# A change to a kernel

A Trainium2 kernel in raw Bass. Each change is traced through the code before it is run; then its result is given, and at the end why.

## The inputs

From the reference program:

~~~python
D_MODEL = 1024
BATCH = 1
SEQ = 512
DEPTH = 1
CHUNK = 64
HEAD_DIM = 64
CONV_GROUPS = 8
CONV_DIM = CONV_GROUPS * HEAD_DIM
RWKV_HEADS = 8
RWKV_DIM = RWKV_HEADS * HEAD_DIM
MIX_DIM = CONV_DIM + RWKV_DIM
CONV_K = 3
DECAY_RANK = 64
ICLR_RANK = 64
GATE_RANK = 160
D_FF = 2816
RWKV_COLS = 3 * RWKV_DIM + DECAY_RANK + ICLR_RANK + GATE_RANK
IN_COLS = 3 * CONV_DIM + RWKV_COLS
RMS_EPS = 1e-6
GN_EPS = HEAD_DIM * 1e-5
DEPTH_2 = 2
Q_BLOCK = 128
EPS = 1e-6
GLA_HEADS = 4
GLA_DK = 64
GLA_DV = 128
GLA_RANK = 16
GLA_TAU = 16.0
DSA_HEADS = 4
DSA_HD = 128
IDX_HEADS = 8
IDX_HD = 64
TOPK_MAX = 256
DIFF_HEADS = 4
DIFF_HD = 64
BR_W = 512
N_BRANCH = 3
N_IN = int(sum(SIZES))
SPLIT_AT = [int(s) for s in np.cumsum(SIZES)[:-1]]
F32 = jnp.float32
_drawn_inputs = setup_inputs
def setup_inputs(seed=0):
    out = dict(first_inputs(seed))
    for name, value in second_inputs(seed + 1).items():
        if name != "x":
            out[name + "_2"] = value
    return out
def setup_inputs(seed=0):
    import zlib
    import numpy as np
    out = dict(_drawn_inputs(seed))
    spreads = {}
    factors = {'w2': 2.688,
     'a0': 2.822,
     'k_k': 5.236,
     'k_a': 4.63,
     'lnx_w': 5.042,
     'lnx_b': 7.663,
     'post_mix_g': 2.888,
     'pre_ffn_g': 2.881,
     'ffn_conv_b': 4.502,
     'post_ffn_g': 4.039,
     'norm_g_2': 3.809,
     'gla_ba_2': 3.949,
     'gla_norm_g_2': 8.0,
     'dsa_qn_g_2': 8.0,
     'dsa_kn_g_2': 8.0,
     'diff_qn_g_2': 8.0,
     'diff_kn_g_2': 8.0,
     'diff_lq1_2': 4.373,
     'diff_lk1_2': 8.0,
     'diff_lq2_2': 3.369,
     'diff_lk2_2': 8.0}
    for name, (base, spread) in spreads.items():
        noise = np.random.default_rng([zlib.crc32(name.encode()), seed]).standard_normal(out[name].shape)
        drawn = base * np.exp(spread * noise) if base else spread * noise
        out[name] = __import__('jax').numpy.asarray(drawn.astype(out[name].dtype))
    for name, factor in factors.items():
        out[name] = (out[name] * factor).astype(out[name].dtype)
    return out
~~~

## The kernel

This version passes the check below. Parts that the changes do not touch are left out, as marked.

~~~python
import concourse.bass as bass
from concourse import mybir
F32 = mybir.dt.float32
F32R = mybir.dt.float32r
ALU = mybir.AluOpType
ACT = mybir.ActivationFunctionType
AX_X = mybir.AxisListType.X
P = 128
T = 512
D = 1024
TT = T // P
KT = D // P
RMS_EPS = 1e-6
BASE = 16544
PW = 256
PANEL = KT * PW
# ... lines 17 to 25 left out
FT = DFF // P
def numbered(sizes):
    at, out = 0, {}
# ... lines 29 to 38 left out
class Panel:
    def __init__(self, name, pieces, kt, tokens, k0):
        self.name = name
        self.k0 = k0
        self.pieces = pieces
# ... lines 44 to 50 stand in the diff
        self.found = {}
        self.moved = {}
class Engine:
    def __init__(self, steps, name, eng, sems):
        self.steps, self.name, self.eng, self.sems = steps, name, eng, sems
        self.done = sems.get(name)
        self.n, self.covered, self.stage = 0, {}, None
    def key(self, step):
        return step if self.stage is None or step[0] in SHARED else (self.stage, step)
    def counted(self, step):
        self.n += 1
        step = self.key(step)
        assert step not in self.steps.found, step
        self.steps.found[step] = (self.name, self.n)
# ... lines 65 to 68 left out
        step = self.key(step)
        assert step not in self.steps.found, step
        self.steps.found[step] = (name, self.steps.moved[name])
    def at(self, step):
        known = self.steps.known
        return known.found[self.key(step)][1] if known else 0
# ... lines 75 to 77 left out
    def point(self, step):
        known = self.steps.known
        return self.sems[known.found[self.key(step)][0] if known else "pe"], self.at(step)
    def so_far(self):
        return self.n if self.steps.known else 0
    def wait_ge(self, sem, value):
        if self.covered.get(sem.name, 0) < value:
            self.covered[sem.name] = value
            self.eng.wait_ge(sem, value)
# ... lines 87 to 91 left out
        at = [start]
        def take(name, shape, dt=F32):
            n = 4
            for s in shape[1:]:
                n *= s
            t = place(name, shape, dt, at[0])
            at[0] += (n + 31) // 32 * 32
            assert at[0] <= nc.sbuf_usable_end // 32 * 32, (name, at[0])
            return t
        return take, at
    take, at = area(BASE)
    m.raw = take("w_raw", [P, 2, PANEL])
    m.wh = take("w_hi", [P, 2, PANEL], F32R)
    m.wl = take("w_lo", [P, 2, PANEL], F32R)
# ... lines 106 to 118 left out
    m.onesP = take("ones", [P, P])
    m.eps = take("eps", [P, 2])
# ... lines 121 to 124 left out
    take, at = area(m.arena)
# ... lines 126 to 146 left out
    m.S = take("state", [P, 2, JT, CK])
# ... lines 148 to 153 left out
    take, at = area(shared)
# ... lines 155 to 168 left out
    take, at = area(m.low_at)
# ... lines 170 to 174 left out
    take, at = area(shared)
# ... lines 176 to 181 left out
    take, at = area(m.low_at)
# ... lines 183 to 187 left out
    take, at = area(m.BK_at)
# ... lines 189 to 192 left out
    take, at = area(m.APR_at)
# ... lines 194 to 199 left out
    take, at = area(m.arena)
# ... lines 201 to 206 left out
    take, at = area(m.arena)
# ... lines 208 to 215 left out
def constants(pool, m):
    q = pool.eng
    def step(ins, name):
        ins.then_inc(pool.done, 1)
        pool.counted(name)
        pool.wait_ge(pool.sems["pool"], pool.at(name))
    step(q.memset(m.prow[:, :], 0.0), "prow zero")
    step(q.memset(m.ident[:, :], 0.0), "ident 0")
    step(q.affine_select(out=m.ident[:, :], in_=m.ident[:, :], compare_op=ALU.not_equal, fill=1.0, base=0,
                         pattern=[[-1, P]], channel_multiplier=1), "ident")
# ... lines 226 to 244 left out
        step(q.affine_select(out=m.smask_w[:, i, :], in_=m.smask_w[:, i, :], compare_op=ALU.is_ge if i else ALU.is_gt,
                        fill=0.0, base=0, pattern=[[1, P]], channel_multiplier=-1), ("table 15", i))
# ... lines 247 to 252 left out
    for v, b in lower:
        step(q.affine_select(out=v, in_=v, compare_op=ALU.is_ge, fill=0.0, base=-b,
                               pattern=[[-2 * b, P // (2 * b)], [0, b]], channel_multiplier=1), ("table 17", b))
    for v, b in lower:
        step(q.affine_select(out=v, in_=v, compare_op=ALU.is_ge, fill=0.0, base=2 * b - 1,
                               pattern=[[2 * b, P // (2 * b)], [0, b]], channel_multiplier=-1), ("table 18", b))
    for d in range(2):
        hv = slice(CK * d, CK * d + CK)
# ... lines 261 to 266 left out
def split_hi(act, m, g, n):
    act.wait_ge(*act.point(("w raw", g)))
    act.wait_ge(act.done, act.so_far())
    if g >= 2:
# ... lines 271 to 276 stand in the diff
    eng.wait_ge(eng.sems["act"], eng.at(("w hi", g)))
    eng.eng.tensor_tensor(m.wl[:, g % 2, c], m.raw[:, g % 2, c], m.wh[:, g % 2, c].bitcast(F32),
                          ALU.subtract).then_inc(eng.done, 1)
    eng.counted(("w lo", g) if half else ("w lo half", g))
def split_lo(eng, m, g, n):
    eng.wait_ge(eng.done, eng.so_far())
    eng.wait_ge(eng.sems["act"], eng.at(("w hi", g)))
    eng.eng.tensor_tensor(m.wl[:, g % 2, 0:n], m.raw[:, g % 2, 0:n], m.wh[:, g % 2, 0:n].bitcast(F32),
                          ALU.subtract).then_inc(eng.done, 1)
    eng.counted(("w lo", g))
# ... lines 287 to 303 left out
def seam_table(act, m, seam):
    act.wait_ge(act.done, act.so_far())
    act.eng.activation(m.stat[:, 1, 0:1], m.eps[:, 0:1], ACT.Sqrt).then_inc(act.done, 1)
    act.counted(seam.key("table"))
def post_sum(act, m, seam, t):
    act.wait_ge(act.sems["pe"], act.at(seam.key("out", t)))
    row_sum(act, m, seam, t, whole(m, t), 0, "post")
def pre_sum(act, m, seam, t):
    act.wait_ge(act.sems["dve"], act.at(seam.key("x", t)))
    row_sum(act, m, seam, t, seam.x[:, t, :], 3, "pre")
def seam_hi(act, m, seam, t):
    for q in range(2):
        act.wait_ge(act.done, act.so_far())
        act.wait_ge(act.sems["pe"], act.at(seam.key("turn", t, q)))
        act.eng.activation(m.hH[:, 4 * q:4 * q + 4, P * t:P * t + P],
                           m.PS[:, seam.bank(t, q), :].rearrange("p (a b) -> p a b", a=4), ACT.Copy).then_inc(act.done, 1)
        act.counted(seam.key("hi", t, q))
def seam_lo(dve, m, seam, t):
    for q in range(2):
        h = slice(4 * q, 4 * q + 4), slice(P * t, P * t + P)
        dve.wait_ge(dve.done, dve.so_far())
        dve.wait_ge(dve.sems["act"], dve.at(seam.key("hi", t, q)))
        dve.eng.tensor_tensor(m.hL[:, h[0], h[1]], m.PS[:, seam.bank(t, q), :].rearrange("p (a b) -> p a b", a=4),
                              m.hH[:, h[0], h[1]].bitcast(F32), ALU.subtract).then_inc(dve.done, 1)
        dve.counted(seam.key("lo", t, q))
def post_add(dve, m, seam, t):
    dve.wait_ge(dve.done, dve.so_far())
    dve.wait_ge(dve.sems["act"], dve.at(seam.key("post sd", t)))
# ... lines 332 to 334 left out
    dve.wait_ge(*dve.point(seam.key("post loaded")))
# ... lines 336 to 341 left out
def half_add(dve, m, seam, t):
    dve.wait_ge(dve.done, dve.so_far())
    dve.wait_ge(dve.sems["pe"], dve.at(seam.key("out", t)))
    dve.eng.tensor_tensor(seam.x[:, t, 2 * PW:D], m.PS[:, t, :], seam.x[:, t, 2 * PW:D], ALU.add).then_inc(dve.done, 1)
    dve.counted(seam.key("x", t))
def pre_norm(dve, m, seam, t):
    dve.wait_ge(dve.done, dve.so_far())
    dve.wait_ge(dve.sems["act"], dve.at(seam.key("pre sd", t)))
# ... lines 350 to 352 left out
    dve.wait_ge(*dve.point(seam.key("pre loaded")))
    if t >= 2:
        dve.wait_ge(dve.sems["pe"], dve.at(seam.key("turn", t - 2, 1)))
# ... lines 356 to 358 left out
def seam_turn(pe, m, banks, seam, t):
    pe.wait_ge(pe.sems["dve"], pe.at(seam.key("xn", t)))
# ... lines 361 to 363 left out
def split_rows(dve, m, rows, step):
# ... lines 365 to 368 left out
    dve.eng.tensor_tensor(m.rnL[:, :], rows, m.rnH[:, :].bitcast(F32), ALU.subtract).then_inc(dve.done, 1)
# ... lines 370 to 373 left out
        last = pe.eng.matmul(out[q, :], m.ind[:, kind, q], x[:, j, :], start=begin, stop=end, skip_group_check=True)
# ... lines 375 to 377 left out
        for step, j, out in outs:
# ... lines 379 to 390 left out
    done, n = {}, 0
    for slot, k in steps.items():
        done[slot] = [(first + i // (2 * KT), i // KT % 2, i % KT) for i in range(n, n + k)]
# ... lines 394 to 405 left out
def turn(pe, m, banks, step, bank, reader, blocks, rows=P, at=0):
    banks.use(bank, reader)
    m.bank[pe.key(step)] = bank
    for i, b in enumerate(blocks):
        n = b.shape[1]
        last = pe.eng.transpose(m.PS[0:n, bank, rows * i:rows * i + rows], b, m.ident[at:at + rows, at:at + rows])
    last.then_inc(pe.done, 1)
    pe.counted(step)
# ... lines 414 to 419 left out
def mixer(m, A, done, sems, seam):
    pe_done, act_done, dve_done, pool_done = (done[n] for n in ("pe", "act", "dve", "pool"))
    PS = m.PS
# ... lines 423 to 435 left out
        sems(n) for n in ("params_loaded", "frows_loaded", "lr_loaded", "g2_loaded", "gain_loaded"))
# ... lines 437 to 460 left out
    def sync(E):
        sp = E.eng
# ... lines 463 to 486 left out
    def tensor(E, banks):
# ... lines 488 to 494 left out
        def turned(step, reader, blocks, rows=P):
# ... lines 496 to 503 left out
        def panel(p, only=None):
            E.wait_ge(*E.point(("w lo", p)))
            H, L = view(m.wh, p), view(m.wl, p)
# ... lines 507 to 539 left out
        panel(4, only=0)
# ... lines 541 to 544 left out
        panel(4, only=1)
# ... lines 546 to 562 left out
        def fill(slot):
            for p, i, k in fill_steps[slot]:
# ... lines 565 to 568 left out
                H, L = view(m.wh, p), view(m.wl, p)
# ... lines 570 to 611 left out
        def half(x, l):
# ... lines 613 to 741 left out
        for before in [("prep", j) for j in range(JT)]:
# ... lines 743 to 795 left out
        def out_part(i, t, ks):
            p, tt = NPROJ + i, slice(P * t, P * t + P)
            H, L = view(m.wh, p), view(m.wl, p)
# ... lines 799 to 1060 left out
    def vector(E):
# ... lines 1062 to 1228 left out
        def tap(p, i, k):
# ... lines 1230 to 1232 left out
            if k == 2:
                ins = dve.tensor_scalar(cv, cu, w, None, ALU.mult)
            else:
                n = 2 - k
                ins = dve.scalar_tensor_tensor(cv[:, n:T], cu[:, 0:T - n], w, cv[:, n:T], ALU.mult, ALU.add)
# ... lines 1238 to 1396 left out
def ffn(m, A, done, sems, seam, after, base):
    pe_done, act_done, dve_done, pool_done = (done[n] for n in ("pe", "act", "dve", "pool"))
    PS = m.PS
# ... lines 1400 to 1402 left out
    DN = FT // 2
    down_base = base + FT
# ... lines 1405 to 1409 left out
    def sync(E):
        sp = E.eng
        up = w_up.rearrange("(k q) n -> q k n", q=P)
        for p in range(FT):
            E.wait_ge(*E.point(("w lo", base + p - 2)))
# ... lines 1415 to 1419 left out
        for kk in range(DN):
            E.wait_ge(*E.point(("w lo", down_base + kk - 2)))
            for i in range(2):
                r = 2 * P * kk + P * i
                sp.dma_start(dn_view(m.raw, kk % 2)[:, i, :], w_down[r:r + P, :]).then_inc(w_loaded[kk % 2], 16)
            E.moved(("w raw", down_base + kk), f"w_loaded{kk % 2}", 2)
            if kk == 8:
                E.wait_ge(dve_done, E.at(("g lo", 5)))
                sp.dma_start(after.post[:, :], A["post_ffn_g"].partition_broadcast(P)).then_inc(gain_loaded, 16)
                E.moved(after.key("post loaded"), "gain_loaded", 1)
                sp.dma_start(after.pre[:, :], A["norm_g_2"][0:1, :].partition_broadcast(P)).then_inc(gain_loaded, 16)
                E.moved(after.key("pre loaded"), "gain_loaded", 1)
    def gpsimd(E):
# ... lines 1433 to 1435 left out
        for kk in range(2):
            g = m.G[:, 2 * kk:2 * kk + 2, :]
            E.wait_ge(dve_done, E.at(("G", 2 * kk + 1)))
            pool.tensor_copy(m.gH[:, kk, :, :], g).then_inc(pool_done, 1)
            E.counted(("g hi", kk))
            E.wait_ge(pool_done, E.at(("g hi", kk)))
            pool.tensor_tensor(m.gL[:, kk, :, :], g, m.gH[:, kk, :, :].bitcast(F32), ALU.subtract).then_inc(pool_done, 1)
            E.counted(("g lo", kk))
    def tensor(E, banks):
        pe = E.eng
        def up(p, i, tt, last):
            H, L = up_view(m.wh, p % 2), up_view(m.wl, p % 2)
# ... lines 1448 to 1450 left out
            ins = project(E, m, (lambda k: H[:, k, c], lambda k: L[:, k, c]),
                          (lambda k: m.hH[:, k, tt], lambda k: m.hL[:, k, tt]), PS[:, b, tt])
            if last:
                ins.then_inc(pe_done, 1)
# ... lines 1455 to 1457 left out
        for half in range(2):
            for q in range(2):
                E.wait_ge(dve_done, E.at(seam.key("lo", 2 * half + q, 1)))
            tt = slice(PW * half, PW * half + PW)
            for p in range(2):
                E.wait_ge(*E.point(("w lo", base + p)))
# ... lines 1464 to 1467 left out
        for p in range(2, FT):
            E.wait_ge(dve_done, E.at(("w lo", base + p)))
            for i in range(2):
                up(p, i, slice(0, T), True)
        def down(kk, t, k):
            H, L = dn_view(m.wh, kk % 2), dn_view(m.wl, kk % 2)
# ... lines 1474 to 1483 left out
        for kk in range(DN - 2):
            E.wait_ge(*E.point(("g lo", kk)))
            E.wait_ge(dve_done, E.at(("w lo", down_base + kk)))
# ... lines 1487 to 1493 left out
        for kk, t in ((A0, 0), (A0, 1), (B0, 0), (B0, 1), (A0, 2), (A0, 3), (B0, 2), (B0, 3)):
            E.wait_ge(dve_done, E.at(("g lo", kk)))
            E.wait_ge(dve_done, E.at(("w lo", down_base + kk)))
# ... lines 1497 to 1506 left out
    def scalar(E):
# ... lines 1508 to 1517 left out
        split_hi(E, m, base + 1, PANEL)
# ... lines 1519 to 1522 left out
        for p in range(FT):
            E.wait_ge(act_done, E.so_far())
            if p >= 2:
                E.wait_ge(dve_done, E.at(("G", p - 2)))
            E.wait_ge(dve_done, E.at(("conv", p, 0)))
            act.activation(m.gel[:, p % 2, :], m.cgu[:, p % 2, 0, :], ACT.Gelu_apprx_tanh).then_inc(act_done, 1)
# ... lines 1529 to 1539 stand in the diff
        post_add(E, m, seam, 0)
        pre_norm(E, m, seam, 0)
        post_add(E, m, seam, 1)
        pre_norm(E, m, seam, 1)
# ... lines 1544 to 1551 left out
        for p in range(FT):
# ... lines 1553 to 1573 left out
            split_lo(E, m, base + p + 2, PANEL)
        for kk in range(2, DN):
            E.wait_ge(dve_done, E.so_far())
            E.wait_ge(act_done, E.at(("g hi", kk)))
# ... lines 1578 to 1584 stand in the diff
           ("gate", 3 * D))
COL, N_IN = numbered(_WIDTHS)
LROW, LROWS = numbered((("norm", KT), ("gla", 1), ("dsa_q", 1), ("dsa_k", 1), ("diff_q", 1), ("diff_k", 1)))
NH = 4
# ... lines 1589 to 1594 stand in the diff
TAKEN, HIDDEN, MASK = -3e38, -1e38, 1e30
def lay_out_layers(nc, m):
    at = [m.arena]
    def take(name, shape, dt=F32, over=None):
        n = 4
        for s in shape[1:]:
            n *= s
        start = at[0] if over is None else over
        t = nc.alloc_sbuf_tensor_at(name, shape, dt, offset=start)
        if over is None:
            at[0] += (n + 31) // 32 * 32
            assert at[0] <= nc.sbuf_usable_end // 32 * 32, (name, at[0])
        return t
    KB = 1024
    mg = at[0]
    m.mg = take("merged", [P, KT, T])
    m.gq = take("gla_q", [P, 2, T], over=mg)
    m.gk = take("gla_k_tokens", [P, TT, 256], over=mg + 4 * KB)
    m.la = take("gla_log_decay", [P, TT, 256], over=mg + 8 * KB)
    m.gt = take("gla_tmp", [P, TT, 256], over=mg + 12 * KB)
    yh = m.low_at
    m.pre3 = take("layer_gain3", [P, D], over=yh)
    m.junk3 = take("layer_squares", [P, D], over=yh + 4 * KB)
    m.xt3 = take("x_tile3", [P, 2, D], over=yh + 8 * KB)
    m.yH = take("y_hi", [P, NH, T], F32R, over=yh)
    m.yL = take("y_lo", [P, NH, T], F32R, over=yh + 8 * KB)
    m.gv = take("gla_v_tokens", [P, TT, BR], over=yh)
    m.St = take("gla_states", [P, 2, CH, P], over=yh + 8 * KB)
    q = at[0]
    m.Q = take("q_feats", [P, NH, T])
    m.K = take("k_feats", [P, NH, T])
# ... lines 1626 to 1632 stand in the diff
    p = at[0]
    m.Px = take("probs", [P, 2, 2, T])
    m.gz = take("gla_z", [P, NH, T], over=p)
    m.relu = take("index_relu", [P, 4, T], over=p)
# ... lines 1637 to 1648 stand in the diff
    m.lam = take("lambda", [P, 8])
    m.lamc = take("lambda_init", [P, 2, 2])
    m.lc = take("lambda_const", [P, 2])
    m.iw = take("index_weights", [P, TT, IH])
    m.dec = take("gla_decay", [P, 2, CH])
    m.top8 = take("top8", [P, 8])
    m.st = take("softmax_stats", [P, 2, 8])
    assert at[0] <= m.fcol_at + 8 * P and end <= m.x_end, (at[0], end)
def layer(m, A, out, done, sems, l, base, seam, after):
    pe_done, act_done, dve_done, pool_done = (done[n] for n in ("pe", "act", "dve", "pool"))
    PS = m.PS
    w_loaded = sems("w_loaded0"), sems("w_loaded1")
    rows_loaded, small_loaded, gain_loaded, stored = (sems(n) for n in ("rows_loaded", "small_loaded", "gain_loaded", "stored"))
    panels = []
    def add(name, pieces, kt=KT, tokens=False, k0=0):
# ... lines 1664 to 1674 left out
    cq, ck, cv, cz = full("cq", 2), full("ck", 2), token_pair("cv", "w_in_2", COL["cv"]), full("cz", 2)
# ... lines 1676 to 1681 left out
    mergeA = merge(0)
    bq, bk, bv, bz = full("bq", 2), full("bk", 2), token_pair("bv", "w_in_2", COL["bv"]), full("bz", 2)
    mergeC = merge(2)
    mergeB = merge(1)
    outs = token_pair("out", "w_out_2", 0) + token_pair("out", "w_out_2", 2 * PW)
# ... lines 1687 to 1692 left out
    def size(p):
        return panels[p].kt * panels[p].w
# ... lines 1695 to 1729 left out
        at = P * sum(range(2, i + 1))
        return m.sc[:, at:at + P * (i + 1)]
    units = [(h, i) for h in range(NH) for i in (3, 2, 1, 0)]
    NU = len(units)
    idx = [(i, h) for i in range(1, TT) for h in range(IH)]
    def sync(E):
        sp = E.eng
        def rows_in():
            rows = [(LROW["norm"], KT, 0, A["norm_g_2"][l:l + 1, :].rearrange("l (a b) -> (l a) b", b=P)),
# ... lines 1739 to 1742 left out
                rows += [(LROW["diff_q"], 1, c, A["diff_qn_g_2"][l:l + 1, :]),
                         (LROW["diff_k"], 1, c, A["diff_kn_g_2"][l:l + 1, :])]
            for r, n, c, src in rows:
                sp.dma_start(m.lrow[r:r + n, c:c + src.shape[1]], src).then_inc(rows_loaded, 16)
# ... lines 1747 to 1754 stand in the diff
            v, at, n = view(m.raw, p), 0, 0
            pieces, kt, k0 = panels[p].pieces, panels[p].kt, panels[p].k0
            ks = kt if len(pieces) > 1 else kt // 2
            for name, c, w in pieces:
                for k in range(0, kt, ks):
# ... lines 1760 to 1763 left out
                    sp.dma_start(v[:, k:k + ks, at:at + w],
                                 s.rearrange("(k q) n -> q k n", q=P)).then_inc(w_loaded[(base + p) % 2], 16)
                    n += 1
                at += w
            E.moved(("w raw", base + p), f"w_loaded{(base + p) % 2}", n)
            if p == 1:
                if l:
                    E.wait_ge(pe_done, E.before(l - 1, ("spv", NU - 1)))
                rows_in()
            if p == NP - 1 and after:
                E.wait_ge(pe_done, E.at(("Lpanel", mergeB + 7, 1)))
                sp.dma_start(after.pre[:, :], A["norm_g_2"][l + 1:l + 2, :].partition_broadcast(P)).then_inc(gain_loaded, 16)
                E.moved(after.key("pre loaded"), "gain_loaded", 1)
        if not after:
            for t in range(TT):
                E.wait_ge(dve_done, E.at(("x", t)))
                sp.dma_start(out[0, P * t:P * t + P, :], m.x[:, t, :]).then_inc(stored, 16)
            sp.wait_ge(stored, 16 * TT)
    def gpsimd(E):
        pool = E.eng
        def step(ins, name):
            ins.then_inc(pool_done, 1)
            E.counted(name)
            E.wait_ge(pool_done, E.at(name))
# ... lines 1788 to 1793 stand in the diff
                step(pool.memset(m.lamc[:, i, 0:1], LAMBDA[i]), ("lambda 0", i))
                step(pool.memset(m.lamc[:, i, 1:2], 1.0 - LAMBDA[i]), ("lambda 1", i))
    def tensor(E, banks):
# ... lines 1797 to 1801 left out
        def panel(p, only=None, half=None):
            a = panels[p]
            E.wait_ge(*E.point(("w lo", base + p)))
            H, W = view(m.wh, p), view(m.wl, p)
            ts = slice(0, T) if half is None else slice(PW * half, PW * half + PW)
# ... lines 1807 to 1830 left out
        def tokens_part(p, t, k):
            a = panels[p]
            H, W = view(m.wh, p), view(m.wl, p)
# ... lines 1834 to 1837 left out
        def token_panel(p, dots=None):
            E.wait_ge(dve_done, E.at(("w lo", base + p)))
# ... lines 1840 to 1849 left out
        def first_out():
            p = outs[0]
            E.wait_ge(dve_done, E.at(("w lo", base + p)))
# ... lines 1853 to 1902 left out
        def values(u, pf):
            h, i = units[u]
            E.wait_ge(act_done, E.at((pf + "pt", u)))
# ... lines 1906 to 1911 left out
        for half in range(2):
            for q in range(2):
                E.wait_ge(dve_done, E.at(seam.key("lo", 2 * half + q, 1)))
            if half:
                panel(lows, half=1)
                panel(iq[0], half=1)
            elif seam.post is None:
                panel(iq[0], only=0, half=0)
                seam_turn(E, m, banks, seam, 2)
                panel(iq[0], only=1, half=0)
                seam_turn(E, m, banks, seam, 3)
                panel(lows, half=0)
            else:
                panel(iq[0], half=0)
                panel(lows, half=0)
                seam_turn(E, m, banks, seam, 2)
                seam_turn(E, m, banks, seam, 3)
# ... lines 1929 to 1935 stand in the diff
            o = start(("z", g), 4 + g, ("la", g))
# ... lines 1937 to 1944 stand in the diff
        panel(gk[0])
        E.wait_ge(act_done, E.at(("Levac", iq[1], 1)))
        index_dots(1, 0)
# ... lines 1948 to 2011 left out
        panel(mergeA, only=0)
# ... lines 2013 to 2041 left out
        panel(mergeC, only=0)
# ... lines 2043 to 2057 left out
        def last_part(p, t):
            E.wait_ge(dve_done, E.at(("w lo", base + p)))
# ... lines 2060 to 2074 left out
    def scalar(E):
        act = E.eng
        def high(p):
            if p < NP:
                split_hi(E, m, base + p, size(p))
        def evac(p, i):
# ... lines 2081 to 2083 left out
            E.wait_ge(act_done, E.so_far())
            E.wait_ge(pe_done, E.at(("Lpanel", p, i)))
            if p == lows:
                act.activation(m.ikf[0:64, :], PS[0:64, b, :], ACT.Copy).then_inc(act_done, 1)
# ... lines 2088 to 2094 stand in the diff
            else:
                dst, scale, fn = featdst[p, i]
                ins = act.activation(dst, PS[0:tiles(p)[i], b, :], fn, scale=scale)
            ins.then_inc(act_done, 1)
            E.counted(("Levac", p, i))
        def relus(i):
            vis = P * (i + 1)
            for h in range(IH):
# ... lines 2103 to 2110 left out
        def square(tag, n, src, *need):
            E.wait_ge(act_done, E.so_far())
            for before in need:
                E.wait_ge(*E.point(before))
# ... lines 2115 to 2122 left out
        def exps(u, pf, comps, scale):
# ... lines 2124 to 2127 left out
            if u > 1:
                E.wait_ge(act_done, E.so_far())
                E.wait_ge(pe_done, E.at((pf + "pt mm", u - 2)))
            for c in comps:
# ... lines 2132 to 2137 left out
                ins = act.activation(dst, src, ACT.Exp, bias=m.st[:, u % 2, 2 + c:3 + c], scale=scale,
                                     accum_out=m.st[:, u % 2, 4 + c:5 + c])
                ins.then_inc(act_done, 1)
# ... lines 2141 to 2143 left out
        def probs_t(u, pf):
            vis = P * (units[u][1] + 1)
            E.wait_ge(act_done, E.so_far())
            E.wait_ge(pe_done, E.at((pf + "pt mm", u)))
# ... lines 2148 to 2150 left out
            act.activation(m.PT[:, u % 2, 0:vis], PS[:, 6, 0:vis], ACT.Copy).then_inc(act_done, 1)
            E.counted((pf + "pt", u))
        def head_out(u, pf):
# ... lines 2154 to 2156 left out
            act.activation(m.O[:, h, P * i:P * i + P], PS[:, 7, 0:P], ACT.Copy).then_inc(act_done, 1)
            E.counted((pf + "out", u))
        def gate(p, i):
            E.wait_ge(act_done, E.so_far())
            E.wait_ge(pe_done, E.at(("Lpanel", p, i)))
            base = max(b for b in (mergeA, mergeB, mergeC) if b <= p)
            r = (p - base) // 2
            if r >= 2:
                E.wait_ge(act_done, E.so_far())
                E.wait_ge(dve_done, E.at(("gated", base, 2 * (r - 2) + i)))
            act.activation(m.sq3[:, 2 * (r % 2) + i, :], PS[:, bank(p, i), :], ACT.Tanh,
                           scale=0.5).then_inc(act_done, 1)
            E.counted(("Levac", p, i))
        def branch_hi(tag, ready):
            for h in range(NH):
                E.wait_ge(act_done, E.so_far())
                E.wait_ge(dve_done, E.at((ready, h)))
                act.activation(m.yH[:, h, :], m.O[:, h, :], ACT.Copy).then_inc(act_done, 1)
                E.counted((tag, h))
        def token_evac(p):
            for t in order(p):
                E.wait_ge(act_done, E.so_far())
                E.wait_ge(pe_done, E.at(("Lpanel", p, t)))
                act.activation(tokdst[p][:, t, :], PS[:, bank(p, t), :], ACT.Copy).then_inc(act_done, 1)
                E.counted(("Levac", p, t))
        def step(p):
            if p in wide:
                if p not in pairs:
                    token_evac(p)
                high(p + 2)
                return
            evac(p, 0)
            high(p + 2)
            evac(p, 1)
# ... lines 2191 to 2220 left out
        act.activation(m.lam[:, 2:4], m.lam[:, 0:2], ACT.Exp).then_inc(act_done, 1)
# ... lines 2222 to 2229 left out
        act.activation(m.gt[:, :, :], m.gt[:, :, :], ACT.Exp, scale=-1.0).then_inc(act_done, 1)
        E.counted("z exp")
        E.wait_ge(act_done, E.so_far())
        act.activation(m.gt[:, :, :], m.gt[:, :, :], ACT.Ln, bias=m.eps[:, 1:2], scale=1.0).then_inc(act_done, 1)
# ... lines 2234 to 2241 left out
        for g in range(2):
# ... lines 2243 to 2245 left out
            act.activation(m.gt[:, 2 * g:2 * g + 2, :], PS[:, 4 + g, :].rearrange("p (a b) -> p a b", a=2),
                           ACT.Exp, scale=1.0 / TAU).then_inc(act_done, 1)
# ... lines 2248 to 2259 left out
        for h in range(NH):
            E.wait_ge(act_done, E.so_far())
            E.wait_ge(pe_done, E.at(("o", h)))
            act.activation(m.O[:, h, :], PS[:, 4 + h, :], ACT.Copy, scale=lname("gla")).then_inc(act_done, 1)
# ... lines 2264 to 2274 left out
        E.wait_ge(act_done, E.so_far())
        E.wait_ge(dve_done, E.at("gla spread done"))
        root("diff sd", "diff ss", 7, 1.0 / 64)
        branch_hi("gla hi", "gla y")
# ... lines 2279 to 2284 stand in the diff
        for u in range(NU):
            probs_t(u, "d")
            if u % 2:
                high(mergeA + u // 2 + 2)
            if u + 2 < NU:
                exps(u + 2, "d", (0, 1), 64 ** -0.5)
            if u + 1 < NU:
                p, i = mergeA + (u + 1) // 2, (u + 1) % 2
                if panels[p].name == "gate":
                    gate(p, i)
            head_out(u, "d")
        for h in range(NH):
            square("dout sq", h, m.O[:, h, :], ("dout", NU - 1), "diff ss", ("gated", mergeA, 7))
        step(bq[0])
        step(bq[1])
# ... lines 2300 to 2316 left out
        gate(mergeC, 0)
        for u in range(NU):
# ... lines 2319 to 2321 left out
            if u + 2 < NU:
                exps(u + 2, "s", (0,), P ** -0.5)
            if u + 1 < NU:
                p, i = mergeC + (u + 1) // 2, (u + 1) % 2
                if panels[p].name == "gate":
                    gate(p, i)
            head_out(u, "s")
# ... lines 2329 to 2345 stand in the diff
            seam_table(E, m, after)
    def vector(E):
        dve = E.eng
        def low(p):
            if p < NP:
                split_lo(E, m, base + p, size(p))
        def evac(p, i):
            if p in by_dve:
                E.wait_ge(dve_done, E.so_far())
                E.wait_ge(pe_done, E.at(("Lpanel", p, i)))
                if p == bq[0] and i == 0:
                    E.wait_ge(dve_done, E.so_far())
                    E.wait_ge(pe_done, E.at(("dlogits", NU - 1)))
                dve.tensor_copy(featdst[p, i][0], PS[:, bank(p, i), :]).then_inc(dve_done, 1)
                E.counted(("Levac", p, i))
        def step(p):
            evac(p, 0)
            low(p + 2)
            evac(p, 1)
        def scores(i):
            vis = P * (i + 1)
            for h in range(IH):
# ... lines 2368 to 2371 left out
                if h == 0:
                    ins = dve.tensor_scalar(s, r, w, None, ALU.mult)
                else:
                    ins = dve.scalar_tensor_tensor(s, r, w, s, ALU.mult, ALU.add)
                ins.then_inc(dve_done, 1)
# ... lines 2377 to 2390 left out
        def bias(i):
            s = score(i)
            E.wait_ge(dve_done, E.so_far())
            dve.tensor_scalar(s, s, TAKEN, 1.0, ALU.is_equal, ALU.subtract).then_inc(dve_done, 1)
# ... lines 2395 to 2411 left out
        def softmax_max(u, pf):
            h, i = units[u]
            vis, st = P * (i + 1), m.st[:, u % 2, :]
# ... lines 2415 to 2426 left out
            if pf == "d":
                ins = dve.tensor_reduce(st[:, 0:2], PS[:, logit_bank(u, 0):logit_bank(u, 0) + 2, 0:vis], AX_X,
                                        ALU.max)
            elif i == 0:
                ins = dve.tensor_reduce(st[:, 0:1], PS[:, 4 + u % 2, 0:vis], AX_X, ALU.max)
            else:
# ... lines 2433 to 2435 left out
                ins = dve.tensor_tensor_reduce(m.Px[:, u % 2, 0, 0:vis], PS[:, 4 + u % 2, 0:vis], score(i),
                                               1.0, -3e38, ALU.add, ALU.max, st[:, 0:1])
            ins.then_inc(dve_done, 1)
# ... lines 2439 to 2442 left out
            dve.tensor_scalar(st[:, 2:2 + n], st[:, 0:n], -scale, None, ALU.mult).then_inc(dve_done, 1)
            E.counted((pf + "max", u))
        def softmax_norm(u, pf):
            vis, st = P * (units[u][1] + 1), m.st[:, u % 2, :]
            n = 2 if pf == "d" else 1
            E.wait_ge(dve_done, E.so_far())
            E.wait_ge(act_done, E.at((pf + "exp", u, n - 1)))
            dve.reciprocal(st[:, 6:6 + n], st[:, 4:4 + n]).then_inc(dve_done, 1)
# ... lines 2451 to 2453 left out
            if pf == "d":
                dve.tensor_scalar(p1, p1, st[:, 7:8], m.lam[:, 5:6], ALU.mult, ALU.mult).then_inc(dve_done, 1)
                E.counted(("weighed", u))
                E.wait_ge(dve_done, E.so_far())
                dve.scalar_tensor_tensor(p0, p0, st[:, 6:7], p1, ALU.mult, ALU.add).then_inc(dve_done, 1)
            else:
                dve.tensor_scalar(p1, p1, st[:, 6:7], None, ALU.mult).then_inc(dve_done, 1)
            E.counted((pf + "normed", u))
        def gated(p, i):
            base = max(b for b in (mergeA, mergeB, mergeC) if b <= p)
# ... lines 2464 to 2471 left out
            if base == mergeA:
                ins = dve.tensor_scalar(g, s, 0.5, None, ALU.mult)
            else:
                ins = dve.scalar_tensor_tensor(g, s, 0.5, g, ALU.mult, ALU.add)
# ... lines 2476 to 2511 left out
        E.wait_ge(pe_done, E.at("turn lrow"))
        dve.tensor_copy(m.lcol[:, 0:LROWS], PS[:, 7, 0:LROWS]).then_inc(dve_done, 1)
        E.counted("lcol")
        E.wait_ge(*E.point("small"))
# ... lines 2516 to 2521 left out
        E.wait_ge(pool_done, E.before(0, ("lambda 1", 1)))
# ... lines 2523 to 2527 left out
        E.wait_ge(pe_done, E.at("turn iw"))
        dve.tensor_scalar(m.iw[:, :, :],
                          PS[:, 6, 0:TT * (RANK + IH)].rearrange("p (t n) -> p t n", t=TT)[:, :, RANK:],
                          64 ** -0.5 * IH ** -0.5, None, ALU.mult).then_inc(dve_done, 1)
# ... lines 2532 to 2534 left out
        dve.tensor_tensor(m.lam[:, 4:5], m.lam[:, 3:4], m.lam[:, 2:3], ALU.subtract).then_inc(dve_done, 1)
        E.counted("lambda diff")
        E.wait_ge(dve_done, E.so_far())
        dve.tensor_tensor(m.lam[:, 5:6], m.lam[:, 4:5], m.lc[:, 0:1], ALU.subtract).then_inc(dve_done, 1)
# ... lines 2539 to 2541 left out
        for g in range(2):
            dve.scalar_tensor_tensor(m.la[:, 2 * g:2 * g + 2, :], PS[:, 4 + g, :].rearrange("p (a b) -> p a b", a=2),
                                     0.0, m.gt[:, 2 * g:2 * g + 2, :], ALU.min, ALU.subtract).then_inc(dve_done, 1)
# ... lines 2545 to 2563 left out
        for c in range(CH):
            for f in range(2):
# ... lines 2566 to 2568 left out
                if c == 0:
                    ins = dve.tensor_copy(m.St[:, f, 0, :], u)
                else:
                    ins = dve.scalar_tensor_tensor(m.St[:, f, c, :], m.St[:, f, c - 1, :], m.dec[:, f, c:c + 1], u,
                                                   ALU.mult, ALU.add)
                ins.then_inc(dve_done, 1)
# ... lines 2575 to 2597 left out
        low(cv[0])
# ... lines 2599 to 2604 left out
        branch_lo("gla lo", "gla hi")
        for n in range(4):
            normed("diff n", "diff spread", n)
        low(cz[0] + 1)
        top(17, 19)
# ... lines 2610 to 2617 stand in the diff
        for u in range(1, NU):
# ... lines 2619 to 2631 stand in the diff
        rows("dout rn", "dout sd")
        top(38, 41)
        evac(bk[0], 0)
        evac(bk[0], 1)
# ... lines 2636 to 2645 left out
        low(bv[0])
# ... lines 2647 to 2654 left out
        low(bz[1])
# ... lines 2656 to 2660 left out
        low(mergeC)
        step(bz[1])
        softmax_max(0, "s")
        softmax_norm(0, "s")
        softmax_max(1, "s")
        softmax_norm(1, "s")
        for u in range(1, NU):
# ... lines 2668 to 2678 stand in the diff
            E.wait_ge(act_done, E.at(("sout", 4 * h + 3)))
            dve.tensor_tensor(o, o, m.Z[:, h, :], ALU.mult).then_inc(dve_done, 1)
            E.counted(("dsa y", h))
        branch_lo("dsa lo", "dsa hi")
        def merged_lo(j):
            E.wait_ge(dve_done, E.so_far())
            E.wait_ge(act_done, E.at(("merged hi", j)))
            dve.tensor_tensor(m.hL[:, j, :], m.mg[:, j, :], m.hH[:, j, :].bitcast(F32),
                              ALU.subtract).then_inc(dve_done, 1)
            E.counted(("merged lo", j))
        for p in range(mergeB, mergeB + 6):
            if panels[p].name == "br":
# ... lines 2691 to 2702 stand in the diff
        for t in order(outs[1]):
            E.wait_ge(dve_done, E.so_far())
            E.wait_ge(pe_done, E.at(("Lpanel", outs[1], t)))
            x = m.x[:, t, 0:2 * PW]
            dve.tensor_tensor(x, PS[:, bank(outs[1], t), :], x, ALU.add).then_inc(dve_done, 1)
            E.counted(("Levac", outs[1], t))
        for t in range(0 if after else TT):
            E.wait_ge(dve_done, E.so_far())
            E.wait_ge(pe_done, E.at(("Lpanel", outs[3], t)))
# ... lines 2712 to 2715 left out
def program(nc, A, out, steps):
    m = lay_out(nc, A)
    lay_out_layers(nc, m)
    m.PS = nc.alloc_psum_tensor("psum", [P, 8, T], F32)
    m.bank = {}
    made = {}
    def sems(name):
# ... lines 2723 to 2730 left out
    parts = [(None, mixer(m, A, made, sems, to_ffn)), (None, ffn(m, A, made, sems, to_ffn, to_first, 18)),
             (0, layer(m, A, out, made, sems, 0, 51, to_first, to_second)),
             (1, layer(m, A, out, made, sems, 1, 104, to_second, None))]
# ... lines 2734 to 2771 left out
        arrays, A = {}, {}
# ... lines 2773 to 2784 left out
~~~

## The check

Each version is built for the chip and then run in the instruction-level simulator with its race detector on. The run must end, and the outputs must be finite and agree with the reference within bounds. A version can fail by a data race, a semaphore race, a deadlock, NaN or inf, wrong values, a read of memory that it has not written, or a refusal by the build. The simulator fills memory that was never written with NaN and refuses most reads of bytes that still belong to an earlier tile.

## Change 1, to the kernel above

~~~diff
--- before.py
+++ after.py
@@ -44,7 +44,7 @@
         self.kt = kt
         self.tokens = tokens
         self.w = sum(c[2] for c in pieces)
-SHARED = ("seam", "w raw", "w hi", "w lo", "w used")
+SHARED = ("seam", "w raw", "w hi half", "w hi", "w lo half", "w lo", "w used")
 class Steps:
     def __init__(self, known=None):
         self.known = known
@@ -271,6 +271,23 @@
         act.wait_ge(act.sems["pe"], act.at(("w used", g - 2)))
     act.eng.activation(m.wh[:, g % 2, 0:n], m.raw[:, g % 2, 0:n], ACT.Copy).then_inc(act.done, 1)
     act.counted(("w hi", g))
+def split_hi_halves(act, m, g, n):
+    act.wait_ge(*act.point(("w raw", g)))
+    if g >= 2:
+        act.wait_ge(act.sems["pe"], act.at(("w used", g - 2)))
+    for half in range(2):
+        c = slice(n // 2 * half, n // 2 * (half + 1))
+        act.wait_ge(act.done, act.so_far())
+        act.eng.activation(m.wh[:, g % 2, c], m.raw[:, g % 2, c], ACT.Copy).then_inc(act.done, 1)
+        act.counted(("w hi", g) if half else ("w hi half", g))
+def split_lo_halves(dve, m, g, n):
+    for half in range(2):
+        c = slice(n // 2 * half, n // 2 * (half + 1))
+        dve.wait_ge(dve.done, dve.so_far())
+        dve.wait_ge(dve.sems["act"], dve.at(("w hi", g) if half else ("w hi half", g)))
+        dve.eng.tensor_tensor(m.wl[:, g % 2, c], m.raw[:, g % 2, c], m.wh[:, g % 2, c].bitcast(F32),
+                              ALU.subtract).then_inc(dve.done, 1)
+        dve.counted(("w lo", g) if half else ("w lo half", g))
 def split_lo_half(eng, m, g, n, half):
     c = slice(n // 2 * half, n // 2 * (half + 1))
     eng.wait_ge(eng.done, eng.so_far())
@@ -1529,11 +1546,14 @@
             E.counted(("gelu", p))
             split_hi(E, m, base + p + 2, PANEL)
         for kk in range(2, DN):
-            split_hi(E, m, down_base + kk, PANEL)
+            if kk < DN - 1:
+                split_hi(E, m, down_base + kk, PANEL)
             E.wait_ge(act_done, E.so_far())
             E.wait_ge(dve_done, E.at(("G", 2 * kk + 1)))
+            E.wait_ge(pe_done, E.at(("dn mm", kk - 2)))
             act.activation(m.gH[:, kk % 2, :, :], m.G[:, 2 * kk:2 * kk + 2, :], ACT.Copy).then_inc(act_done, 1)
             E.counted(("g hi", kk))
+        split_hi_halves(E, m, down_base + DN - 1, PANEL)
         seam_table(E, m, after)
     def vector(E):
         dve = E.eng
@@ -1578,7 +1598,9 @@
             dve.tensor_tensor(m.gL[:, kk % 2, :, :], m.G[:, 2 * kk:2 * kk + 2, :], m.gH[:, kk % 2, :, :].bitcast(F32),
                               ALU.subtract).then_inc(dve_done, 1)
             E.counted(("g lo", kk))
-            split_lo(E, m, down_base + kk, PANEL)
+            if kk < DN - 1:
+                split_lo(E, m, down_base + kk, PANEL)
+        split_lo_halves(E, m, down_base + DN - 1, PANEL)
     return sync, gpsimd, tensor, scalar, vector
 _WIDTHS = (("gq", 256), ("gk", 256), ("gv", 512), ("ga", 16), ("gz", 512), ("bq", 512), ("bk", 512), ("bv", 512),
            ("iq", 512), ("ik", 64), ("iw", 8), ("bz", 512), ("cq", 512), ("ck", 512), ("cv", 512), ("cz", 512),
@@ -1589,6 +1611,7 @@
 IH = 8
 CH = T // 64
 RANK = 16
+LOWS = RANK + IH
 TAU = 16.0
 TOP = 128
 LAMBDA = tuple(0.8 - 0.6 * 2.718281828459045 ** (-0.3 * l) for l in range(2))
@@ -1626,7 +1649,6 @@
     m.V = take("v_toks", [P, TT, BR])
     m.Z = take("z_feats", [P, NH, T])
     m.ikf = take("ik_feats", [P, T], over=q + 8 * KB)
-    m.lw = take("lowrank_iw", [RANK + IH, T], over=q + 24 * KB)
     o = at[0]
     m.O = take("branch_out", [P, NH, T])
     m.sq3 = take("squares3", [P, NH, T])
@@ -1637,12 +1659,12 @@
     pt = at[0]
     m.PT = take("probs_t", [P, 2, T])
     m.rn3 = take("norm_rows3", [P, T], over=pt)
-    m.wa2 = take("gla_wa2", [RANK, 256], over=pt)
-    m.ba = take("gla_ba", [1, 256], over=pt + KB)
     m.lam_in = take("lambda_in", [P, 4, 64], over=pt + 2 * KB)
     m.lamt = take("lambda_tmp", [P, 2, 64], over=pt + 3 * KB)
     m.lrow = take("layer_rows", [LROWS, P], over=pt + 7 * KB // 2)
     m.sc = take("index_scores", [P, P * sum(range(2, TT + 1))])
+    m.lw = take("lowrank_iw", [LOWS + LOWS // 3, T])
+    m.wa2 = take("gla_wa2", [LOWS + LOWS // 3, 256])
     m.later = m.bd
     at[0], end = m.fcol_at, at[0]
     m.lcol = take("layer_cols", [P, 16])
@@ -1747,8 +1769,10 @@
             E.moved("rows", "rows_loaded", len(rows))
             for i, n in enumerate(("diff_lq1_2", "diff_lk1_2", "diff_lq2_2", "diff_lk2_2")):
                 sp.dma_start(m.lam_in[:, i, :], A[n][l:l + 1, :].partition_broadcast(P)).then_inc(small_loaded, 16)
-            sp.dma_start(m.wa2[:, :], A["gla_wa2_2"][l, :, :]).then_inc(small_loaded, 16)
-            sp.dma_start(m.ba[:, :], A["gla_ba_2"][l:l + 1, :]).then_inc(small_loaded, 16)
+            if l == 0:
+                E.wait_ge(pool_done, E.at("low ones"))
+            sp.dma_start(m.wa2[0:RANK, :], A["gla_wa2_2"][l, :, :]).then_inc(small_loaded, 16)
+            sp.dma_start(m.wa2[LOWS:LOWS + 1, :], A["gla_ba_2"][l:l + 1, :]).then_inc(small_loaded, 16)
             E.moved("small", "small_loaded", 6)
         for p in range(NP):
             E.wait_ge(*E.point(("w lo", base + p - 2)))
@@ -1788,6 +1812,8 @@
         if l == 0:
             E.wait_ge(pe_done, E.before(None, ("y mean", JT - 1)))
             E.wait_ge(dve_done, E.before(None, ("conv", FT - 1, 1)))
+            step(pool.memset(m.wa2[:, :], 0.0), "low zeros")
+            step(pool.memset(m.lw[:, :], 1.0), "low ones")
             step(pool.affine_select(out=m.later[:, :], in_=m.later[:, :], compare_op=ALU.is_gt, fill=0.0, base=0,
                                     pattern=[[-1, P]], channel_multiplier=1), "later 3")
             for i in range(2):
@@ -1929,7 +1955,7 @@
         E.wait_ge(*E.point("rows"))
         turn(E, m, banks, "turn lrow", 7, "lcol", [m.lrow[:, :]], rows=LROWS)
         E.wait_ge(act_done, E.at(("Levac", lows, 0)))
-        turn(E, m, banks, "turn iw", 6, "iw", [m.lw[:, P * t:P * t + P] for t in range(TT)],
+        turn(E, m, banks, "turn iw", 6, "iw", [m.lw[0:LOWS, P * t:P * t + P] for t in range(TT)],
              rows=RANK + IH)
         E.wait_ge(*E.point("small"))
         for g in range(2):
@@ -1937,8 +1963,7 @@
             for q in range(2):
                 t = 2 * g + q
                 oo = o[:, 256 * q:256 * q + 256]
-                pe.matmul(oo, m.lw[0:RANK, P * t:P * t + P], m.wa2[:, :], start=True, stop=False)
-                last = pe.matmul(oo, m.onesP[0:1, :], m.ba[:, :], start=False, stop=True)
+                last = pe.matmul(oo, m.lw[:, P * t:P * t + P], m.wa2[:, :], start=True, stop=True)
             last.then_inc(pe_done, 1)
             E.counted(("z", g))
         panel(iq[1])
@@ -2088,7 +2113,7 @@
                 E.counted("ik low")
                 act.activation(m.ikf[64:P, :], PS[0:64, b, :], ACT.Copy).then_inc(act_done, 1)
                 E.counted("ik high")
-                ins = act.activation(m.lw[:, :], PS[64:64 + RANK + IH, b, :], ACT.Copy)
+                ins = act.activation(m.lw[0:LOWS, :], PS[64:64 + LOWS, b, :], ACT.Copy)
             elif panels[p].tokens:
                 ins = act.activation(tokdst[p][:, 2 * i:2 * i + 2, :],
                                      PS[:, b, :].rearrange("p (a b) -> p a b", a=2), ACT.Copy)
@@ -2279,6 +2304,9 @@
         step(cv[1])
         step(cz[0])
         step(cz[1])
+        E.wait_ge(act_done, E.so_far())
+        act.activation(m.st[:, 0, 2:4], m.eps[:, :], ACT.Exp).then_inc(act_done, 1)
+        E.counted("exp table")
         exps(0, "d", (0, 1), 64 ** -0.5)
         exps(1, "d", (0, 1), 64 ** -0.5)
         gate(mergeA, 0)
@@ -2329,17 +2357,24 @@
         E.wait_ge(act_done, E.so_far())
         E.wait_ge(pe_done, E.at(("Lpanel", mergeC + 7, 1)))
         branch_hi("dsa hi", "dsa y")
-        for p in range(mergeB, mergeB + 7):
+        for p in range(mergeB, mergeB + 6):
             if panels[p].name == "gate":
                 gate(p, 0)
                 gate(p, 1)
             high(p + 2)
-        for j in range(KT):
+        def merged_hi(j):
             E.wait_ge(act_done, E.so_far())
             E.wait_ge(dve_done, E.at(("gated", mergeB, j)))
             act.activation(m.hH[:, j, :], m.mg[:, j, :], ACT.Copy).then_inc(act_done, 1)
             E.counted(("merged hi", j))
+        gate(mergeB + 6, 0)
+        gate(mergeB + 6, 1)
+        split_hi_halves(E, m, base + outs[0], size(outs[0]))
+        for j in range(KT - 2):
+            merged_hi(j)
         high(outs[1])
+        merged_hi(KT - 2)
+        merged_hi(KT - 1)
         high(outs[2])
         high(outs[3])
         if after:
@@ -2610,8 +2645,9 @@
         for n in range(4, 8):
             normed("diff n", "diff spread", n)
         low(mergeA)
-        step(cz[1])
+        E.wait_ge(act_done, E.at("exp table"))
         softmax_max(0, "d")
+        low(mergeA + 1)
         softmax_norm(0, "d")
         softmax_max(1, "d")
         softmax_norm(1, "d")
@@ -2619,13 +2655,14 @@
             p, i = mergeA + u // 2, u % 2
             if u + 1 < NU:
                 softmax_max(u + 1, "d")
+            if i == 0:
+                low(p + 1)
             top(18 + u, 19 + u)
             if u + 1 < NU:
                 softmax_norm(u + 1, "d")
             if panels[p].name == "br":
                 gated(p, i)
-            if i:
-                low(p + 2)
+        low(bq[1])
         step(bq[0])
         top(34, 38)
         step(bq[1])
@@ -2668,11 +2705,13 @@
             p, i = mergeC + u // 2, u % 2
             if u + 1 < NU:
                 softmax_max(u + 1, "s")
+            if i == 0:
+                low(p + 1)
+            if u + 1 < NU:
                 softmax_norm(u + 1, "s")
             if panels[p].name == "br":
                 gated(p, i)
-            if i:
-                low(p + 2)
+        low(mergeB + 1)
         for h in range(NH):
             o = m.O[:, h, :]
             E.wait_ge(dve_done, E.so_far())
@@ -2691,12 +2730,13 @@
                 gated(p, 0)
                 gated(p, 1)
             low(p + 2)
-        low(outs[0])
+        split_lo_halves(E, m, base + outs[0], size(outs[0]))
         for j in range(KT - 2):
             merged_lo(j)
         for i in range(2):
             gated(mergeB + 7, i)
-            merged_lo(KT - 2 + i)
+        merged_lo(KT - 2)
+        merged_lo(KT - 1)
         low(outs[1])
         low(outs[2])
         low(outs[3])
~~~

### Trace

1. Hunks in order.
- `SHARED` gains `"w hi half"` and `"w lo half"`.
- New `split_hi_halves`, `split_lo_halves` work on `m.raw`, `m.wh`, `m.wl` slot g%2.
- ffn scalar: the split of panel DN-1 moves behind the loop, in halves; `("dn mm", kk - 2)` is awaited before `gH`.
- ffn vector: same for the low half.
- `LOWS = 24`. `m.lw` becomes [32, T], `m.wa2` [32, 256], each with its own space behind `m.sc`; `m.ba` goes.
- sync: wait for `"low ones"` at l == 0; the bias lands in `wa2` row 24.
- gpsimd: two memsets.
- tensor: one matmul per token tile for z, on banks 4 and 5.
- scalar: lows evacuation into `lw[0:LOWS]`; an Exp into `m.st[:, 0, 2:4]`; the merge B tail reordered.
- vector: `step(cz[1])` replaced by a wait; `low` calls moved in three loops.

2. Do the halves cover and protect the panel? For n = 2048 the slices are 0:1024 and 1024:2048. ACT waits `("w raw", g)` and `("w used", g - 2)` before either half. DVE half 0 waits `"w hi half"`, half 1 waits `"w hi"`. The write to `wl` therefore follows PE's last use of that slot. The next DMA into `raw` waits `("w lo", g)`, counted on half 1, with the preceding DVE half covered by `dve.so_far()`. The subtraction has two SBUF inputs at partition 0, so the Vector engine quadrant hang does not apply.

3. Key collisions? The half names now carry no stage, but g is a global panel number: 50 = 40 + 10 for the ffn if `base` is 18 (18 + 22 + 10), and base + outs[0] in each layer. Each tuple is distinct. A bare string such as `"low ones"` has `step[0]` = "l", which is not in `SHARED`, so it is stored under stage 0; both pool and sync at l == 0 use that stage.

4. The ffn tail. Previously the wait for `w used` of down panel kk-2 in `split_hi` also protected `gH[:, kk % 2]`. At kk = 10 that split is now later, so PE might still read `gH[:, 0]` for kk = 8. The line `E.wait_ge(pe_done, E.at(("dn mm", kk - 2)))` closes it, with kk-2 from 0 to 8. The line that counts `"dn mm"` is left out, so its existence cannot be confirmed. For `gL`, DVE waits `g hi kk`, which follows the same PE step. Cycle test: g hi 10 needs dn mm 8, which needs g lo 8 and w lo 8, both earlier on DVE. Then w hi 10 needs w used 8. No return edge appears.

5. The z product. `lw` rows 0:16 are low rank, 16:24 index weights, 24:32 ones. `wa2` rows 0:16 hold weights, 16:24 zero, row 24 the bias, 25:32 zero. The sum over 32 rows is low-rank product plus bias, plus finite times zero. The output is [128, 256], 1 KiB of a bank. Does `start=True` for q = 1 hurt q = 0? It clears bits over the bank but not data, and q = 0 is already a complete group. All operands start at partition 0.

6. Who writes each byte before it is read? `wa2[:, :]` and `lw[:, :]` are memset by pool. `step` waits for pool's own completion each time. Sync waits `"low ones"` before the two DMAs into `wa2`, so the zero memset precedes them. PE waits `"small"`, which is 6 DMAs (4 + 2), so rows 24:32 of `lw` are also ordered for PE. In layer 1 sync waits `("spv", NU - 1)` of layer 0 before `rows_in`, far past the z reads, and rows 16:24 and 25:32 are untouched.

7. Can ACT's write of `lw[0:24]` run beside the ones memset in layer 0? ACT waits only `("Lpanel", lows, 0)` directly. A transitive edge exists through panel 2: sync issues it after `rows_in`, hence after `"low ones"`, and `high(2)` waits its `w raw`. `step(p)` is `evac(p, 0)`, `high(p + 2)`, `evac(p, 1)`, so if iq[0] is evacuated before lows, ACT has passed `high(2)`. PE computes iq[0] first in the half-0 pass, which fits; the ACT calls are in lines left out. The order is plausible, not shown closed.

8. Do the new addresses overlap live ffn data? From `m.arena`: merged 16 KiB, Q/K/V/Z 32, O and sq3 16, Px 8, PT 4, sc 4.5, so `lw` starts at 80.5 KiB and `wa2` ends at 83.5 KiB. The memsets run after `("conv", FT - 1, 1)` and `("y mean", JT - 1)`. From the access shapes the ffn needs G 44, gH 8, gL 8, cgu 8, gel 4: 72 KiB, below 80.5. Its remaining buffers, which may lie above, are left out, as are `m.x_end` and the base total. The growth is 3 KiB and the total cannot be formed.

9. The Exp warm-up writes `m.st[:, 0, 2:4]` from `m.eps[:, :]`, two finite columns. DVE waits `"exp table"` before `softmax_max(0, "d")` overwrites columns 2:4. In layer 1 the last reader of those columns was ACT's own exps, covered by `act_done` so_far. Finite values, no race.

10. Does DVE's wait create a cycle? ACT must first finish `step(cz[1])`. That holds `high(mergeA + 1)`, needing w lo and w used of cz[1]; `low(cz[0] + 1)` is earlier on DVE. Lpanel(cz[1], 1) is already implied by w used. The removed step's `low(mergeA + 1)` reappears after `softmax_max(0)`. Its `evac` matters only if cz[1] is in `by_dve`, a definition left out; ACT retains `step(cz[1])`.

11. The d loop. u = 1: no low. u = 2: `low(mergeA + 2)`. u = 8: `low(mergeA + 5)`. u = 14: `low(mergeA + 8)`, then `low(bq[1])` as +9. Every panel comes once. At u = 2 DVE waits w hi +2, issued by ACT at u = 1 before exps(3); softmax_norm(3) comes afterwards. High +2 needs w used of mergeA, whose tile 1 needs no later low. At u = 14, high +8 was issued at ACT's u = 13. The s loop gives mergeC+2 to +8 = mergeB, then `low(mergeB + 1)`; the B loop starts at +2.

12. The merge B tail. ACT's loop now stops after high(+7). Gate panel +6 follows, then halves of outs[0] at +8. `merged_hi` 0..5 need gated 0..5, all done in DVE's loop; both gate evacuations of +6 precede the overwrite of `hH`. `high(outs[1])` needs w used +7 and w lo +7, available. DVE then does gated 6, 7 and merged_lo 6, 7, whose highs follow. No cycle.

13. Weighing. The printed lines show no fault. The riskiest new access is the pair of memsets into fresh arena bytes; the operand side is closed by `E.wait_ge(pool_done, E.at("low ones"))` with PE's wait for `"small"`, while the overlap and ACT's order rest on unseen lines. A data race there is the main alternative. The expectation is a pass.

Verdict before the run: it passes the check (chance of passing: 71 in 100).

### Result

The version failed with a data race.

~~~text
RaceCondition: Single-core race (core 0)
WRITE(lowrank_iw_162) without proper synchronization with prior op WRITE(lowrank_iw_162) which is Pool instruction #73, but this WRITE is only synchronized with Pool instructions through #71.
Prior Instruction I-842 :  PL Memset wait:S[pool_done]>=67 out=[dt.float32@lowrank_iw_162_set:[[512, 32], [1, 512]]] mode=Const constant=1065353216  update:S[pool_done]++1
Current Instruction I-12669 : ACT Activation out=[dt.float32@lowrank_iw_162_set:[[512, 24], [1, 512]]] in=[dt.float32@psum_set+263168:[[4096, 24], [1, 512]], 0, 1, 0] func=ActivationFunctionType.Copy  update:S[act_done]++1
~~~

## Trying a fix

Step 7 found it. `lowrank_iw_162` is `m.lw`: Pool instruction #73 is its ones memset over 32 rows, and ACT's 24-row evacuation is ordered only through #71. The path through `high(2)` did not close it. ACT itself must wait for `"low ones"`.

~~~diff
--- before.py
+++ after.py
@@ -2114,4 +2114,6 @@
                 act.activation(m.ikf[64:P, :], PS[0:64, b, :], ACT.Copy).then_inc(act_done, 1)
                 E.counted("ik high")
+                if l == 0:
+                    E.wait_ge(pool_done, E.at("low ones"))
                 ins = act.activation(m.lw[0:LOWS, :], PS[64:64 + LOWS, b, :], ACT.Copy)
             elif panels[p].tokens:
~~~

The wait stands directly before ACT's write, so the memset of all 32 rows has completed first. PE's reads follow ACT's count, and layer 1 needs no new wait because it has no memset. Before both memsets Pool waits only for mixer and ffn events, so no cycle appears. No count or space changes. The remaining risk is a later fault in the moved splits that this race hid; a pass is expected. Chance of passing: 86 in 100.

The patched version passed the check.

The pass confirms that ACT's direct wait closes the reported race and that no later fault stops this check; the patched version was not run on a chip. The patch cures the fault: the order it adds is the one the two overlapping writes need, and the rest of the change stays. The moved splits, the reordered tail and the Exp warm-up passed only together, so none is proven alone. The try says that ACT itself must wait; a chain of waits through other engines that reached ACT before this write would have ordered it too.

## Why change 1 failed

The deciding rule, from the message and the Trainium skill's overview ("Trainium Architecture — The Big Picture"), is that engines are ordered only through semaphores. Sync's wait on `"low ones"` reaches PE through `"small"`, after ACT's evacuation was already allowed. Before the change Pool did not write `m.lw`, so ACT needed no such wait.

A chip has no such order either. A late memset would put 1.0 over the low-rank and index rows. The memset becomes ready back in the ffn, so this may be rare; it was not run.

The trace in hindsight. Step 7 asked the right question, then leaned the wrong way: "PE computes iq[0] first in the half-0 pass, which fits". A panel is complete only after both halves, and the half-1 pass prints `panel(lows, half=1)` before `panel(iq[0], half=1)`. That suggests `lows` is ready first, so its evacuation would likely come before any `high(2)` that a later step supplies. Within one panel's step, `evac(p, 0)` stands before `high(p + 2)`, so the edge through panel 2 needed another panel's step ahead of it, which the trace assumed.

Step 6 proved the order for PE and for the DMAs into `wa2`, not for ACT, the other writer of `lw`. Step 13 then called the operand side closed by sync's wait, which did not order ACT's write, and left ACT's order to unseen lines, with a data race as the main alternative. The sums in step 8 recount correctly: 80.5 and 83.5 KiB. The overlap it feared is not what the message reports, and the patched version passes with those addresses unchanged. Step 1 miscounts: the diff moves `low` calls in two loops, the d loop and the s loop, not three; the B loop keeps its `low(p + 2)`.

To carry over. When a change adds a one-time fill of a buffer on one engine, check that a chain of waits, direct or through other engines, leads from the fill to the first write of those bytes by each other engine or DMA; a wait that reaches only the later reader does not order the two writes.
